# A change to a kernel

A Trainium2 kernel in Tile. Each change is traced through the code before it is run; then its result is given, and at the end why.

## The inputs

From the reference program:

~~~python
D_MODEL = 1024
BATCH = 1
SEQ = 256
DEPTH = 1
CHUNK = 64
N_META = 16
SSD_HEADS = 16
SSD_HEAD_DIM = 64
SSD_INNER = SSD_HEADS * SSD_HEAD_DIM
SSD_GROUPS = 4
SSD_STATE = 128
SSD_CONV = 4
SSD_CONV_DIM = SSD_INNER + 2 * SSD_GROUPS * SSD_STATE
DA_HEADS = 8
DA_HEAD_DIM = 64
DA_V_DIM = 2 * DA_HEAD_DIM
DA_QK_WIDTH = DA_HEADS * 2 * DA_HEAD_DIM
DA_V_WIDTH = DA_HEADS * DA_V_DIM
Q_BLOCK = 128
N_BRANCH = 2
IN_SIZES = (SSD_INNER, SSD_CONV_DIM, SSD_HEADS, DA_QK_WIDTH, DA_QK_WIDTH, DA_V_WIDTH, N_BRANCH * D_MODEL)
IN_COLS = SSD_INNER + SSD_CONV_DIM + SSD_HEADS + 2 * DA_QK_WIDTH + DA_V_WIDTH + N_BRANCH * D_MODEL
N_EXPERTS = 32
TOP_K = 4
D_FF = D_MODEL
SWIGLU_LIMIT = 7.0
SWIGLU_ALPHA = 1.702
MOE_BLOCK = 128
DEEPNORM_ALPHA = (2.0 * DEPTH) ** 0.25
DEEPNORM_BETA = (8.0 * DEPTH) ** -0.25
LN_EPS = 1e-5
RMS_EPS = 1e-6
kernel_name = "hybrid_ssd_diffattn_moe_streaming"
~~~

The reference program's inputs, by name, type and shape:

~~~text
x: float32 [1, 256, 1024]
meta_tokens: float32 [16, 1024]
ln_in_g: float32 [1024]
ln_in_b: float32 [1024]
w_in: float32 [1, 1024, 8208]
b_gate: float32 [1, 2048]
conv_w: float32 [1, 4, 2048]
conv_b: float32 [1, 2048]
dt_bias: float32 [1, 16]
a_log: float32 [1, 16]
d_skip: float32 [1, 16]
ssd_norm_w: float32 [1, 1024]
w_ssd_out: float32 [1, 1024, 1024]
lam_q1: float32 [1, 64]
lam_k1: float32 [1, 64]
lam_q2: float32 [1, 64]
lam_k2: float32 [1, 64]
subln_w: float32 [1, 128]
w_da_out: float32 [1, 1024, 1024]
w_out: float32 [1, 1024, 1024]
ln1_g: float32 [1, 1024]
ln1_b: float32 [1, 1024]
w_router: float32 [1, 1024, 32]
b_router: float32 [1, 32]
w_gate_up: float32 [1, 32, 1024, 2048]
b_gate_up: float32 [1, 32, 2048]
w_down: float32 [1, 32, 1024, 1024]
b_down: float32 [1, 32, 1024]
ln2_g: float32 [1, 1024]
ln2_b: float32 [1, 1024]
~~~

## The kernel

This version passes the check below. Parts that the changes do not touch are left out, as marked.

~~~python
import math
from contextlib import ExitStack
import concourse.bass as bass
import concourse.tile as tile
from concourse import mybir
from concourse.masks import make_identity
from concourse._compat import with_exitstack
F32 = mybir.dt.float32
F32R = mybir.dt.float32r
BF = mybir.dt.bfloat16
I32 = mybir.dt.int32
U32 = mybir.dt.uint32
AF = mybir.ActivationFunctionType
ALU = mybir.AluOpType
AX = mybir.AxisListType
ET = mybir.EngineType
PSUM = bass.MemoryType.PSUM
D = 1024
KD = D // 128
NM = 16
NB = 2
S = 256
T = NM + S
HS = 16
PH = 64
GR = 4
NH = 8
NE = 32
TOPK = 4
LN_EPS = 1e-5
RMS_EPS = 1e-6
ALPHA = 2.0 ** 0.25
LAM0 = 0.8 - 0.6 * math.exp(-0.0)
O_Z = 0
O_X = 1024
O_DT = 3072
O_Q = 3088
O_K = O_Q + 1024
O_V = O_K + 1024
O_G = O_V + 1024
# ... lines 41 to 48 left out
):
    nc = tc.nc
    V, A, G, TE = nc.vector, nc.scalar, nc.gpsimd, nc.tensor
    cp = ctx.enter_context(tc.tile_pool(name="cp", bufs=1))
    pg = ctx.enter_context(tc.tile_pool(name="pg", bufs=1))
    wk = ctx.enter_context(tc.tile_pool(name="wk", bufs=2))
    ps = ctx.enter_context(tc.tile_pool(name="ps", bufs=1, space=PSUM))
    def page(i, shape, dt, name):
        return pg.tile([128] + list(shape), dt, tag=i if isinstance(i, str) else f"pg{i}", name=name)
    def pj(shape, name):
        return ps.tile(shape, F32, tag="pj", name=name, bufs=4)
    def ax(shape, name):
        axn[0] += 1
        return ps.tile(shape, F32, tag=("ax", "pd")[axn[0] % 2 if front[0] else 0], name=name, bufs=2)
    axn, front = [0], [True]
    def row_bc(ap, n):
        return ap.to_broadcast([128, n])
# ... lines 66 to 68 left out
    def small(shape):
        n = math.prod(shape[1:])
        t = fc[0:shape[0], fcn[0]:fcn[0] + n]
        fcn[0] += n
        assert fcn[0] <= 2 * D
        if len(shape) == 3:
            t = t.rearrange("p (a b) -> p a b", a=shape[1])
        return t
    def scratch(*slots):
        w2n[0] += 1
        return w2[:, slots[w2n[0] % len(slots)], :]
    ident = cp.tile([128, 128], F32, name="ident")
# ... lines 81 to 84 left out
    G.affine_select(out=triu, in_=ones, pattern=[[1, 128]], compare_op=ALU.is_ge, fill=0.0,
                    base=0, channel_multiplier=-1)
    m1f = small([128, 128])
    G.affine_select(out=m1f, in_=ones, pattern=[[-1, 128]], compare_op=ALU.is_gt, fill=0.0,
                    base=0, channel_multiplier=1)
    m1r = cp.tile([128, 128], F32R, name="m1r", tag="m1")
    A.copy(m1r, m1f)
    trib = cp.tile([128, 2, 128], BF, name="trib", tag="tri")
    strib, onesb = trib[:, 0], trib[:, 1]
    V.tensor_sub(strib, triu, ident)
    V.memset(onesb, 1.0)
    iota0 = cp.tile([128, NE], F32, name="iota0")
    G.iota(iota0, pattern=[[1, NE]], base=0, channel_multiplier=0, allow_small_or_imprecise_dtypes=True)
    eye4 = cp.tile([128, NE], F32, name="eye4")
# ... lines 99 to 101 left out
    grp4 = cp.tile([128, 4], F32, name="grp4")
# ... lines 103 to 105 left out
    iota = cp.tile([128, 128], F32, name="iota")
    G.iota(iota, pattern=[[1, 128]], base=1, channel_multiplier=0, allow_small_or_imprecise_dtypes=True)
    def rsqrt(v, n, rows=128, name="r"):
        t = wk.tile([128, 16], F32, tag="rs_t", name=name + "t")[:rows, :n]
        r = wk.tile([128, 16], F32, tag="rs_r", name=name + "r", bufs=3)[:rows, :n]
# ... lines 111 to 123 left out
    def rsqrt_act(v, n, name, between=None):
        t = wk.tile([128, 16], F32, tag="rs_t", name=name + "t")[:, :n]
        r = wk.tile([128, 16], F32, tag="rs_r", name=name + "r", bufs=3)[:, :n]
        A.activation(t, v, AF.Sqrt)
        if between:
            between()
        V.reciprocal(r, t)
        V.tensor_mul(t, r, r)
        V.tensor_mul(t, t, v)
        V.tensor_scalar(r, r, -0.5, None, ALU.mult)
        V.scalar_tensor_tensor(r, t, -3.0, r, ALU.add, ALU.mult)
        return r
    def mm3(p, wh, wl, xh, xl, k, first, last):
        TE.matmul(p, wh, xh, start=first, stop=False)
        TE.matmul(p, wh, xl, start=False, stop=False)
        TE.matmul(p, wl, xh, start=False, stop=last)
    state = {"raw": 0, "half": 0}
    def fetch(src, name, at=None):
        i = state["raw"]
        state["raw"] += 1
        raw = page((0, 1, 6)[i % 3] if at is None else at, [src.shape[1], src.shape[2]], F32, f"wr_{name}")
        nc.sync.dma_start(raw, src)
        return raw, name
    def split_part(raw, name, s, E):
        h = raw.shape[1] // 2
        i = state["half"]
        state["half"] += 1
        hl = page(3 + i % 3, [2, h, raw.shape[2]], F32R, f"wh_{name}_{s}")
        r = raw[:, s * h:(s + 1) * h, :]
        A.copy(hl[:, 0], r)
        E.tensor_sub(hl[:, 1], r, hl[:, 0].bitcast(F32))
        return hl
    def stage(src, name, pool=False, at=None, raw=None):
        raw = raw or fetch(src, name, at)
        return [split_part(*raw, s, G if pool and s else V) for s in range(2)]
    def row(hl, k, cs):
        n = hl[0].shape[2]
        return hl[k // n][:, 0, k % n, cs], hl[k // n][:, 1, k % n, cs]
    def w_cols(w, c0):
        return w[0, :, c0:c0 + 256].rearrange("(k p) c -> p k c", p=128)
    def proj_t(w, c0, xh, xl, lo_t, n, evac, name, pool=False, acc_ps=None, parts=None):
        hl = parts or stage(w_cols(w, c0), name, pool)
        p = [(acc_ps or pj)([128, n], f"{name}_{j}") for j in range(2)]
        for k in range(KD):
            for j in range(2):
                mm3(p[j], *row(hl, k, slice(j * 128, (j + 1) * 128)),
                    xh[:, k, lo_t:lo_t + n], xl[:, k, lo_t:lo_t + n], k, k == 0, k == KD - 1)
        for j in range(2):
            evac(j, p[j])
    xt = page(7, [NB, D], F32, "xt")
    mt = page(15, [D], F32, "mt")[:NM]
    NV = 64 + 16 + 16 + 8 + 1
# ... lines 176 to 184 left out
    lamv = cp.tile([1, 4, 64], F32, name="lamv", tag="pb")
    gb = page(16, [2, D], F32, "gb0")
    hh = cp.tile([128, NB, D], F32, name="hh", tag="hh")
    hTh = pg.tile([128, KD, T], F32R, tag="d1", name="hTh")
    hTl = pg.tile([128, KD, T], F32R, tag="d2", name="hTl")
    hm = mt
    def rows(v):
        return v.rearrange("(t p) -> t p", p=128)
    early = {}
    with tc.manual_schedule(engines={ET.SP, ET.PE, ET.DVE, ET.Activation, ET.Pool}):
# ... lines 195 to 199 left out
        for cc in (4, 5):
# ... lines 201 to 217 left out
        mv3 = wk.tile([128, 3, 2], F32, tag="mv3", name="mv3", bufs=1)
        V.memset(mv3[:, 2, :], 1.0)
        ve3 = wk.tile([128, 3], F32, tag="ve3", name="ve3", bufs=1)
        for b in (0, 2, 1):
            src, nr = (xt[:, b, :], 128) if b < 2 else (mt, NM)
            sb_ = wk.tile([128, 2, 6], F32, tag="bst", name=f"bst{b}", bufs=3)[:nr]
# ... lines 224 to 239 left out
        p4 = [ps.tile([128, T], F32, tag="pd", name=f"xbc4_{j}", bufs=2) for j in range(2)]
        def turn_in(k):
            p = hp[k] = pj([128, T], f"hT{k}")
            TE.transpose(p[:, 0:NM], hm[:, k * 128:(k + 1) * 128], ident[:NM, :NM])
            for b in range(NB):
                TE.transpose(p[:, NM + b * 128:NM + (b + 1) * 128], hh[:, b, k * 128:(k + 1) * 128], ident)
        def scale_in(k):
            f, p = w2[:, k % 4, 0:T], hp[k]
            if k % 2:
                A.activation(f, p, AF.Identity, bias=vT3[:, 8 + k:9 + k], scale=vT3[:, k:k + 1])
            else:
                V.tensor_scalar(f, p, vT3[:, k:k + 1], vT3[:, 8 + k:9 + k], ALU.mult, ALU.add)
        def split_in(k):
            f = w2[:, k % 4, 0:T]
            A.copy(hTh[:, k, :], f)
            V.tensor_sub(hTl[:, k, :], f, hTh[:, k, :].bitcast(F32))
        def front4(k):
            for j in range(2):
                mm3(p4[j], *row(hl4, k, slice(j * 128, (j + 1) * 128)), hTh[:, k, :], hTl[:, k, :],
                    k, k == 0, k == KD - 1)
        LAG = 3
# ... lines 261 to 286 left out
        vT2 = cp.tile([128, 16], F32, name="vT2")
# ... lines 288 to 306 left out
    bct = pg.tile([128, 8, T], F32, tag="d4", name="bct")
    xst = pg.tile([128, 8, T], F32, tag="d5", name="xst")
    def xbc_chunk(cc):
        dst = (xst, 2 * cc) if cc < 4 else (bct, 2 * cc - 8)
        d = dst[0][:, dst[1]:dst[1] + 2, :]
        def evac(j, p):
            t = 2 * cc + j
            o = d[:, j, :]
            A.activation(o, p, AF.Identity, bias=vT[:, 64 + t:65 + t], scale=vT[:, 48 + t:49 + t])
            for s in range(1, 4):
                wc = vT[:, (3 - s) * 16 + t:(3 - s) * 16 + t + 1]
                V.scalar_tensor_tensor(o[:, s:], p[:, :T - s], wc, o[:, s:], ALU.mult, ALU.add)
        if cc == 4:
            for j in range(2):
                evac(j, p4[j])
        else:
            proj_t(w_in, O_X + cc * 256, hTh, hTl, 0, T, evac, f"xbc{cc}", pool=True,
                   parts=hl5 if cc == 5 else None)
        e = wk.tile([128, 2, T], F32, tag="sil", name=f"sil{cc}")
        A.activation(e, d, AF.Tanh)
        V.scalar_tensor_tensor(d, e, 1.0, d, ALU.add, ALU.mult)
    sz = page(9, [NB, D], F32, "sz")
    def z_chunk(cc):
        hl = stage(w_cols(w_in, O_Z + cc * 256), f"z{cc}")
        ps_ = [pj([128, 256], f"z{cc}_{b}") for b in range(NB)]
        for k in range(KD):
            for b in range(NB):
                sl = slice(NM + b * 128, NM + (b + 1) * 128)
                mm3(ps_[b], hTh[:, k, sl], hTl[:, k, sl], *row(hl, k, slice(0, 256)), k, k == 0, k == KD - 1)
        for b in range(NB):
            p = ps_[b]
            o = sz[:, b, cc * 256:(cc + 1) * 256]
            A.activation(o, p, AF.Tanh, scale=0.5)
            V.scalar_tensor_tensor(o, o, 1.0, p, ALU.add, ALU.mult)
    SS = {}
    def ssd_am(c):
        for nm, a in (("h", avh), ("l", avl)):
            t = page({"h": 7, "l": 8}[nm], [16, 128], F32R, f"am{nm}{c}")
            SS["am" + nm, c] = t
            G.tensor_tensor(t, triu[:, None, :].to_broadcast([128, 16, 128]),
                            a.bitcast(F32)[:, 1 + c, :, None].to_broadcast([128, 16, 128]), ALU.mult)
    def ssd_btok():
# ... lines 349 to 351 left out
        for g in range(GR):
            TE.transpose(p[:, g, :], bct[:, g, NM:NM + 128], ident)
        A.copy(bt, p)
        p2 = ax([128, GR, 128], "btm_ps")
        btm = bb[0:NM, 1]
        for g in range(GR):
            TE.transpose(p2[0:NM, g, :], bct[:, g, 0:NM], ident)
        V.tensor_copy(btm, p2[0:NM])
        SS["bt"], SS["btm"] = bt, btm
    def ssd_cb(c):
        p = ax([128, GR, 128], f"cb_ps{c}")
        sl = slice(NM + c * 128, NM + (c + 1) * 128)
        for g in range(GR):
            TE.matmul(p[:, g, :], bct[:, g, sl], bct[:, 4 + g, sl], start=True, stop=True)
        t = scratch(c).rearrange("p (g s) -> p g s", g=GR)
        V.tensor_tensor(t, p, triu[:, None, :].to_broadcast([128, GR, 128]), ALU.mult)
        SS["cb", c] = t
    def ssd_xs(half):
        if half == 0:
# ... lines 371 to 373 left out
            SS["xdd"], SS["xdm"] = xx[:, 0], xx[0:NM, 1]
        cs = slice(half * 512, (half + 1) * 512)
        hs = slice(half * 8, (half + 1) * 8)
        for c in range(NB):
            p = ax([128, 4, 128], f"xs_ps{half}{c}")
            for t in range(4):
                TE.transpose(p[:, t, :], xst[:, half * 4 + t, NM + c * 128:NM + (c + 1) * 128], ident)
            p8 = p.rearrange("p t (h e) -> p (t h) e", e=PH)
            V.tensor_tensor(SS["xdt"][:, c, cs].rearrange("p (h e) -> p h e", e=PH), p8,
# ... lines 383 to 389 left out
        for t in range(4):
            TE.transpose(p[0:NM, t, :], xst[:, half * 4 + t, 0:NM], ident)
        V.tensor_tensor(SS["xdm"][:, cs].rearrange("p (h e) -> p h e", e=PH),
                        p[0:NM].rearrange("p t (h e) -> p (t h) e", e=PH),
                        ddm[:, hs, None].to_broadcast([NM, 8, PH]), ALU.mult)
    def ssd_state(half):
        if half == 0:
            SS["pv"] = page(12, [NB, D], F32, "prev")
        cs = slice(half * 512, (half + 1) * 512)
        hs = slice(half * 8, (half + 1) * 8)
        p0 = ax([128, 512], f"s0_{half}")
        p1 = ax([128, 512], f"s1_{half}")
        for i in range(2):
            g = 2 * half + i
            gs_ = slice(g * 256, (g + 1) * 256)
            TE.matmul(p0[:, i * 256:(i + 1) * 256], SS["btm"][:, g, :], SS["xdm"][:, gs_], start=True, stop=True)
            TE.matmul(p1[:, i * 256:(i + 1) * 256], SS["bt"][:, g, :], SS["xdd"][:, gs_], start=True, stop=True)
        A.copy(SS["pv"][:, 0, cs], p0)
        q1 = SS["pv"][:, 1, cs]
        G.tensor_tensor(q1.rearrange("p (h e) -> p h e", e=PH),
# ... lines 410 to 412 left out
    def ssd_y(c, half):
        if c == 0 and half == 0:
            SS["y"] = page(13, [NB, D], F32, "y")
        cs = slice(half * 512, (half + 1) * 512)
        hs = slice(half * 8, (half + 1) * 8)
        yd = ax([128, 8, PH], f"yd{c}{half}")
        for i in range(2):
# ... lines 420 to 426 left out
            for h in range(4):
                hd = 4 * g + h
                TE.matmul(yd[:, 4 * i + h, :], w[:, h, :], SS["xdt"][:, c, hd * PH:(hd + 1) * PH],
                          start=True, stop=True)
        yo = ax([128, 8, PH], f"yo{c}{half}")
# ... lines 432 to 439 left out
    def ssd_norm(c):
        y = SS["y"][:, c, :]
        G.tensor_mul(y, y, sz[:, c, :])
        sq = sqt
        st = wk.tile([128, 4], F32, tag="sst", name=f"sst{c}")
        for g in range(GR):
            A.activation(sq, y[:, g * 256:(g + 1) * 256], AF.Square, accum_out=st[:, g:g + 1])
        V.tensor_scalar(st, st, 1.0 / 256.0, 4.0 * RMS_EPS, ALU.mult, ALU.add)
        r = rsqrt(st, 4, name=f"sn{c}")
        y4 = y.rearrange("p (g e) -> p g e", e=256)
        V.tensor_tensor(y4, y4, r[:, :, None].to_broadcast([128, 4, 256]), ALU.mult)
    def ssd_yT():
        yh = page(11, [KD, S], F32R, "yTh")
        yl = page(10, [KD, S], F32R, "yTl")
        for k in range(KD):
            p = ax([128, S], f"yT{k}")
            for c in range(NB):
                TE.transpose(p[:, c * 128:(c + 1) * 128], SS["y"][:, c, k * 128:(k + 1) * 128], ident)
            nw = vT[:, 96 + k:97 + k]
            A.activation(yh[:, k, :], p, AF.Identity, scale=nw)
            V.scalar_tensor_tensor(yl[:, k, :], p, nw, yh[:, k, :].bitcast(F32), ALU.mult, ALU.subtract)
        SS["yT"] = (yh, yl)
    AT = {}
    def k_chunk(cc):
        if cc == 0:
            AT["k"] = pg.tile([128, NH, T], F32, tag="d5", name="kT")
        def evac(j, p):
            A.copy(AT["k"][:, 2 * cc + j, :], p)
        proj_t(w_in, O_K + cc * 256, hTh, hTl, 0, T, evac, f"k{cc}")
    def q_chunk(cc):
        if cc % 2 == 0:
            t = page(7 + cc // 2, [4, 4, 128], F32, f"qbd{cc // 2}")
            AT["q", cc // 2] = t
            G.memset(t[0:64, :, :, 64:128], 0.0)
            G.memset(t[64:128, :, :, 0:64], 0.0)
        t = AT["q", cc // 2]
        def evac(j, p):
            hd = (2 * cc + j) % 4
            A.copy(t[0:64, hd, :, 0:64], p[0:64].rearrange("p (c q) -> p c q", q=64))
            A.copy(t[64:128, hd, :, 64:128], p[64:128].rearrange("p (c q) -> p c q", q=64))
        proj_t(w_in, O_Q + cc * 256, hTh, hTl, NM, S, evac, f"q{cc}")
    def v_chunk(cc):
# ... lines 482 to 486 left out
        vt = wk.tile([128, 2, T], F32, tag="sil", name=f"vT{cc}")
        def evac(j, p):
            A.copy(vt[:, j, :], p)
        proj_t(w_in, O_V + cc * 256, hTh, hTl, 0, T, evac, f"v{cc}")
        cs = slice(cc * 256, (cc + 1) * 256)
        for b in range(NB):
            p = ax([128, 256], f"vt_ps{cc}{b}")
            for j in range(2):
                TE.transpose(p[:, j * 128:(j + 1) * 128], vt[:, j, b * 128:(b + 1) * 128], ident)
            A.copy(AT["v"][:, b, cs], p)
        p = ax([128, 256], f"vt_ps{cc}m")
        for j in range(2):
            TE.transpose(p[0:NM, j * 128:(j + 1) * 128], vt[:, j, 256:T], ident)
        V.tensor_copy(AT["v2"][:, cs], p[0:NM])
    KE = [NM + 64, NM + 128, NM + 192, NM + 256]
    PO = [0, 128, 272, 528]
    PWID = 800
    def att_init():
        pt = page(12, [2, 1024], F32, "pbuf")
        AT["p"] = pt
        for i in range(2):
            G.memset(pt[:, i, KE[0]:128], 0.0)
            G.memset(pt[:, i, PO[2] + KE[2]:PO[2] + 256], 0.0)
        V.memset(AT["wx"][:, 0:2, :, 0:64], 0.0)
        AT["o"] = page(13, [NB, NH, 128], F32, "oda")
        AT["oss"] = small([128, NH, NB])
    def att_scores(h):
# ... lines 514 to 516 left out
        qb = AT["q", h // 4]
        sc = []
        for c in range(4):
            o = (0, KE[0], 0, KE[2])[c]
            s_ = (sA if c < 2 else sB)[:, o:o + KE[c]]
            TE.matmul(s_, qb[:, h % 4, c, :], AT["k"][:, h, 0:KE[c]], start=True, stop=True)
            sc.append(s_)
        mx = wk.tile([128, 4], F32, tag="mx", name=f"mx{h}")
        for c in range(4):
            V.tensor_reduce(mx[:, c:c + 1], sc[c], AX.X, ALU.max)
        V.tensor_scalar(mx, mx, -0.125, None, ALU.mult)
        sm = wk.tile([128, 4], F32, tag="sm", name=f"sm{h}")
        for c in range(4):
            A.activation(pt[:, PO[c]:PO[c] + KE[c]], sc[c], AF.Exp, bias=mx[:, c:c + 1], scale=0.125,
                         accum_out=sm[:, c:c + 1])
        AT["sm", h] = sm
    def att_out(h):
# ... lines 534 to 536 left out
        sd = wk.tile([128, 4, 64], F32, tag="sd", name=f"sd{h}")
        V.tensor_tensor(sd, eye2[:, None, :].to_broadcast([128, 4, 64]),
                        sm[:, :, None].to_broadcast([128, 4, 64]), ALU.mult)
        wp = ax([128, 512], f"wT_ps{h}")
        for c in range(4):
            TE.matmul(wp[:, c * 64:(c + 1) * 64], pt[:, PO[c]:PO[c] + 128], sd[:, c, :], start=True, stop=True)
        for c in (2, 3):
            TE.matmul(wp[:, 128 + c * 64:192 + c * 64], pt[:, PO[c] + 128:PO[c] + 256], sd[:, c, :],
                      start=True, stop=True)
        TE.matmul(wp[0:NM, 384:448], pt[:, PO[1] + 128:PO[1] + 144], sd[:, 1, :], start=True, stop=True)
        TE.matmul(wp[0:NM, 448:512], pt[:, PO[3] + 256:PO[3] + 272], sd[:, 3, :], start=True, stop=True)
        wt = scratch(0, 1, 2, 3)
        A.copy(wt[:, 0:384], wp[:, 0:384])
        wx = AT["wx"][:, h % 2]
        A.copy(wx[:, :, 64:128], wp[0:NM, 384:512].rearrange("p (a q) -> p a q", q=64))
        op = ax([128, 2, 128], f"o_ps{h}")
        v, v2 = AT["v"], AT["v2"]
        hs = slice(h * 128, (h + 1) * 128)
        TE.matmul(op[:, 0, :], wt[:, 0:128], v[:, 0, hs], start=True, stop=False)
        TE.matmul(op[:, 0, :], wx[:, 0, :], v[0:NM, 1, hs], start=False, stop=True)
# ... lines 557 to 561 left out
        for b in range(NB):
            A.activation(sq[:, 0:128], op[:, b, :], AF.Square, accum_out=AT["oss"][:, h, b:b + 1])
    def att_norm(hf):
        if hf == 0:
            AT["oh"] = page(10, [KD, S], F32R, "oTh")
            AT["ol"] = page(11, [KD, S], F32R, "oTl")
        hs = slice(hf * 4, (hf + 1) * 4)
        t = wk.tile([128, 4, NB], F32, tag="ont", name=f"ont{hf}")
        V.tensor_scalar(t, AT["oss"][:, hs, :], 1.0 / 128.0, RMS_EPS, ALU.mult, ALU.add)
# ... lines 571 to 574 left out
        for h in range(hf * 4, hf * 4 + 4):
            p = ax([128, S], f"oT{h}")
            for b in range(NB):
                TE.transpose(p[:, b * 128:(b + 1) * 128], AT["o"][:, b, h, :], ident)
            A.activation(AT["oh"][:, h, :], p, AF.Identity, scale=sub8)
            V.scalar_tensor_tensor(AT["ol"][:, h, :], p, sub8, AT["oh"][:, h, :].bitcast(F32),
                                   ALU.mult, ALU.subtract)
    GT = {}
    gd = page("acc", [KD, S], F32, "gd")
    def gate_chunk(cc):
        if cc == 0:
            GT["s"] = page(15, [KD, S], F32, "gs")
        def evac(j, p):
            t = 2 * cc + j
            o = GT["s"][:, t, :] if t < 8 else gd[:, t - 8, :]
            A.activation(o, p, AF.Tanh, bias=nbg[:, t:t + 1], scale=0.5)
        proj_t(w_in, O_G + cc * 256, hTh, hTl, NM, S, evac, f"g{cc}")
    def ssd_out(cc):
        def evac(j, p):
            o = GT["s"][:, 2 * cc + j, :]
            V.scalar_tensor_tensor(o, o, 1.0, p, ALU.add, ALU.mult)
        proj_t(w_ssd_out, cc * 256, *SS["yT"], 0, S, evac, f"so{cc}")
    MG = {}
    def da_out(cc):
        if cc == 0:
            MG["h"] = page(13, [KD, S], F32R, "mh")
            MG["l"] = page(16, [KD, S], F32R, "ml")
        def evac(j, p):
            t = 2 * cc + j
            o = gd[:, t, :]
            V.scalar_tensor_tensor(o, o, 1.0, p, ALU.add, ALU.mult)
            V.tensor_add(o, o, GT["s"][:, t, :])
            A.copy(MG["h"][:, t, :], o)
            V.tensor_sub(MG["l"][:, t, :], o, MG["h"][:, t, :].bitcast(F32))
        proj_t(w_da_out, cc * 256, AT["oh"], AT["ol"], 0, S, evac, f"do{cc}", acc_ps=ax)
    mix = []
    def mix_chunk(cc):
        if cc == 0:
            for b in range(NB):
                for n in range(2):
                    mix.append(pj([128, 512], f"mix{b}{n}"))
        hl = stage(w_out[0, cc * 256:(cc + 1) * 256, :].rearrange("(a p) c -> p a c", p=128), f"wo{cc}",
                       at=None)
# ... lines 618 to 620 left out
        for a, b, n in abn:
            k = 2 * cc + a
            sl = slice(b * 128, (b + 1) * 128)
            mm3(mix[2 * b + n], MG["h"][:, k, sl], MG["l"][:, k, sl], *row(hl, a, slice(n * 512, (n + 1) * 512)),
                k, k == 0, k == KD - 1)
    xbc_chunk(4)
# ... lines 627 to 633 left out
    A.activation(dtr, dps, AF.Identity, bias=dtb)
# ... lines 635 to 645 left out
    A.activation(su, su, AF.Exp, scale=-1.0)
# ... lines 647 to 658 left out
    avh = cp.tile([128, 3, 16], F32R, name="avh")
    avl = cp.tile([128, 3, 16], F32R, name="avl")
# ... lines 661 to 724 left out
    gb1 = pg.tile([128, 2, D], F32, tag="d2", name="gb1")
    nc.gpsimd.dma_start(gb1[:, 0, :], row_bc(ln1_g, D))
    nc.gpsimd.dma_start(gb1[:, 1, :], row_bc(ln1_b, D))
    wr = wk.tile([128, KD, NE], F32, tag="sd", name="wr")
    nc.gpsimd.dma_start(wr, w_router[0].rearrange("(k p) e -> p k e", p=128))
    br = cp.tile([128, NE], F32, name="br")
# ... lines 731 to 734 left out
    bgt = [wk.tile([96, D], BF, tag="sil", name=f"bgt{i}") for i in range(2)]
    for i in range(2):
        r_, o_ = bgr[:, i * D:(i + 1) * D], bgt[i]
        A.copy(o_, r_)
        V.tensor_sub(r_, r_, o_)
        for q in (1, 2):
            A.copy(o_[32 * q:32 * q + 32], r_[32 * q:32 * q + 32])
        V.tensor_sub(r_[64:96], r_[64:96], o_[64:96])
        A.copy(o_[64:96], r_[64:96])
    sel = cp.tile([96, NE], BF, name="sel")
    V.tensor_add(sel, ident[:96, 0:32], ident[:96, 32:64])
    V.tensor_add(sel, sel, ident[:96, 64:96])
    for cc in range(4):
        da_out(cc)
    for cc in range(3):
        mix_chunk(cc)
    h1 = hh
    wrg = cp.tile([128, KD, NE], F32, tag="pb", name="wrg")
    V.tensor_tensor(wrg, wr, vT2[:, 0:8, None].to_broadcast([128, KD, NE]), ALU.mult)
    h1T = pg.tile([128, KD, S], F32, tag="d1", name="h1T")
# ... lines 755 to 757 left out
    mv1 = wk.tile([128, 3, 2], F32, tag="mv3", name="mv1", bufs=1)[:, 0:NB]
    ve1 = wk.tile([128, 3], F32, tag="ve3", name="ve1", bufs=1)[:, 0:NB]
    lg = cp.tile([128, NB, NE], F32, name="lg")
    gt = cp.tile([128, NB, NE], F32, name="gt")
    cgb = gt
    lsc = wk.tile([128, 2], F32, tag="lsc", name="lsc", bufs=1)
    t8 = cp.tile([128, NB, 8], F32, name="t8")
    i8 = cp.tile([128, NB, 8], U32, name="i8")
    lsb = wk.tile([128, S], F32, tag="sd", name="lsb")
    bs1 = [wk.tile([128, 2, 6], F32, tag="bst", name=f"l1st{b}", bufs=3) for b in range(NB)]
    def residual(b, n):
        o = hh[:, b, n * 512:(n + 1) * 512]
        V.scalar_tensor_tensor(o, o, 2.0 * ALPHA, mix[2 * b + n], ALU.mult, ALU.add)
        V.bn_stats(bs1[b][:, n, :], o)
    def turn_res(b, q):
        p = pj([128, 4, 128], f"h1T{b}{q}")
        for j in range(4):
            k = 4 * q + j
            TE.transpose(p[:, j, :], hh[:, b, k * 128:(k + 1) * 128], ident)
        A.copy(h1T[:, 4 * q:4 * q + 4, b * 128:(b + 1) * 128], p)
    def logits(b, q):
        bs_ = slice(b * 128, (b + 1) * 128)
        for j in range(4):
            TE.matmul(lps[32 * j:32 * j + 32, bs_], wrg[:, 4 * q + j, :], h1T[:, 4 * q + j, bs_],
                      start=q == 0, stop=q == 1)
    with tc.manual_schedule(engines={ET.PE, ET.DVE, ET.Activation}):
        mix_chunk(3)
        A.activation(ve1, ident[:, 0:NB], AF.Sqrt)
        residual(0, 0)
        residual(0, 1)
# ... lines 788 to 791 left out
        for i, y_ in enumerate((8, 0)):
            for k in range(KD):
                q = 32 * (k % 4)
                TE.matmul(lps[q:q + 32, S + i:S + i + 1], wr[:, k, :], vT2[:, y_ + k:y_ + k + 1],
                          start=k < 4, stop=k >= 4)
        A.copy(lsc[:, 0:1], lps[:, S:S + 1])
        A.activation(lsc[:, 1:2], lps[:, S + 1:S + 2], AF.Copy, scale=-1.0)
        turn_res(1, 0)
# ... lines 800 to 810 left out
        r1 = rsqrt_act(ve1, NB, "r1")
        A.copy(lsb[:, 0:128], lps[:, 0:128])
        logits(1, 1)
        A.copy(lsb[:, 128:256], lps[:, 128:256])
        for b in range(NB):
            TE.matmul(lgp[:, b, :], lsb[:, b * 128:(b + 1) * 128], eye4, start=True, stop=True)
        for b in range(NB):
            V.scalar_tensor_tensor(lg[:, b, :], cgb[:, 1, :], mv1[:, b, 0:1], lgp[:, b, :], ALU.mult, ALU.add)
        V.scalar_tensor_tensor(ve1, mv1[:, :, 0], -1.0, r1, ALU.mult, ALU.mult)
        for b in range(NB):
            V.scalar_tensor_tensor(lg[:, b, :], lg[:, b, :], r1[:, b:b + 1], cgb[:, 0, :], ALU.mult, ALU.add)
        for b in range(NB):
            A.activation(h1[:, b, :], h1[:, b, :], AF.Identity, bias=ve1[:, b:b + 1], scale=r1[:, b:b + 1])
        for b in range(NB):
            V.max(t8[:, b, :], lg[:, b, :])
        for b in range(NB):
            V.max_index(i8[:, b, :], t8[:, b, :], lg[:, b, :])
        eq = cp.tile([128, NB, TOPK, NE], F32, tag="pb", name="eq")
        for b in range(NB):
            V.tensor_tensor(eq[:, b], iota0[:, None, :].to_broadcast([128, TOPK, NE]),
                            i8[:, b, 0:TOPK, None].to_broadcast([128, TOPK, NE]), ALU.is_equal)
    maskb = cp.tile([128, NB, NE], BF, name="maskb")
    with nc.allow_low_precision(reason="sums of at most one 1"):
        V.tensor_reduce(maskb, eq.rearrange("p b j e -> p b e j"), AX.X, ALU.add)
    pos = ax([128, NB, NE], "pos")
    TE.matmul(pos[:, 0, :], strib, maskb[:, 0, :], start=True, stop=True)
    TE.matmul(pos[:, 1, :], onesb, maskb[:, 0, :], start=True, stop=False)
    TE.matmul(pos[:, 1, :], strib, maskb[:, 1, :], start=False, stop=True)
    cnp = ax([1, NE], "cnp")
    TE.matmul(cnp, onesb[:, 0:1], maskb[:, 0, :], start=True, stop=False)
    TE.matmul(cnp, onesb[:, 0:1], maskb[:, 1, :], start=False, stop=True)
    posm = cp.tile([128, NB, NE], F32, name="posm")
    V.scalar_tensor_tensor(posm, pos, 1.0, maskb, ALU.add, ALU.mult)
    cnt = cp.tile([1, NE], I32, name="cnt")
    V.tensor_copy(cnt, cnp)
    cmf = cp.tile([1, 1], F32, name="cmf")
    V.tensor_reduce(cmf, cnp, AX.X, ALU.max)
    cmx = cp.tile([1, 1], I32, name="cmx")
    V.tensor_copy(cmx, cmf)
    nm1 = cp.tile([128, NB, 1], F32, name="nm1")
    gsum = cp.tile([128, NB], F32, name="gsum")
    gth = cp.tile([128, NB, NE], F32, name="gth")
    def gates():
        V.tensor_scalar(nm1, t8[:, :, 0:1], -1.0, None, ALU.mult)
        for b in range(NB):
            A.activation(gt[:, b, :], lg[:, b, :], AF.Exp, bias=nm1[:, b, :])
            V.scalar_tensor_tensor(gt[:, b, :], gt[:, b, :], 1.0, maskb[:, b, :], ALU.mult, ALU.mult,
                                   accum_out=gsum[:, b:b + 1])
        V.reciprocal(gsum, gsum)
        for b in range(NB):
            V.tensor_scalar(gt[:, b, :], gt[:, b, :], gsum[:, b:b + 1], None, ALU.mult)
        V.tensor_scalar(gth, gt, 0.5, None, ALU.mult)
    PGS = [9, "d4", "d5", 8, 7, "w2", "fc", 14, 12, 15, 10, 11, "acc", 6, 0, 1, 3, 4, 5]
    NS = len(PGS)
    PE_ = KD + KD // 2
    ES = 32
    GE = 128 // ES
    slot = {}
    def load_page(i, s=None):
        e, k = divmod(i, PE_)
        if e >= NE:
            return
        s = i % NS if s is None else s
        if s not in slot:
            slot[s] = page(PGS[s], [2, D], F32, f"ring{s}")
        t = slot[s]
        if k < KD:
            nc.sync.dma_start(t.rearrange("p u c -> p (u c)"), w_gate_up[0, e, k * 128:(k + 1) * 128, :])
        else:
            r = (k - KD) * 256
            w = w_down[0, e, r:r + 256, :].rearrange("(p a) c -> p a c", a=2)
            if i == NE * PE_ - 1:
                for a in range(2):
                    nc.sync.dma_start(t[:, a], w[:, a])
            else:
                nc.sync.dma_start(t, w)
    def weights(e, k):
        return slot[(e * PE_ + k) % NS]
    def follow(e, k):
        load_page(e * PE_ + k + NS)
    yrow = page(13, [2, D], F32, "yrow")
    G.memset(yrow[:, 1, :], 0.0)
    ext = page(16, [2 * D], F32, "ext")
    xTx = ext[:, 0:512].rearrange("p (k s) -> p k s", k=KD)
    oh = ext[:, 512:1024].rearrange("p (b s) -> p b s", b=NB)
    bdn, yx = ext[0:NE, 1024:2048], ext[0:64, 1024:2048]
    nc.scalar.dma_start(bdn, b_down[0])
    w1 = pg.tile([128, 2, KD, 128], F32, tag="d1", name="w1")
    pgb = [[cp.tile([128, 128], F32, name=f"pgb{i}{b}", tag=t) for b, t in enumerate(ts)]
           for i, ts in enumerate((("m1", "tri"), ("pgb10", "pgb11")))]
    pgx = cp.tile([128, NB, 128], F32, tag="pb", name="pgx")[0:64]
    pgx = [pgx[:, b] for b in range(NB)]
    ap = [[pj([128, 512], f"acc{b}{n}") for n in range(2)] for b in range(NB)]
    def pick_group(g):
        for i in range(2):
            for b in range(NB):
                V.tensor_tensor(oh[:, b, 128 * i:128 * i + 128].rearrange("p (a s) -> p a s", a=GE),
                                iota[:, None, ES * i:ES * i + ES].to_broadcast([128, GE, ES]),
                                posm[:, b, g * GE:(g + 1) * GE, None].to_broadcast([128, GE, ES]), ALU.is_equal)
    def pick(e, off, name):
        eo = wk.tile([128, NB, 64], F32, tag="sd", name=f"eo{name}")
        for b in range(NB):
            V.tensor_scalar(eo[:, b, :], iota[:, 0:64], float(off), posm[:, b, e:e + 1], ALU.add, ALU.is_equal)
        return eo
    def gather_group(name, ks, raw=False):
        for k0 in ks:
# ... lines 917 to 921 left out
            if raw:
                for j in range(2):
                    k = k0 + j
                    A.activation(w1[:, :, k, :], p[:, j, :].rearrange("p (i s) -> p i s", i=2), AF.Identity,
                                 bias=vT2[:, 8 + k:9 + k], scale=vT2[:, k:k + 1])
            else:
                A.copy(w1[:, :, k0:k0 + 2, :].rearrange("p i k s -> p k i s"),
                       p.rearrange("p k (i s) -> p k i s", i=2))
    def gather(eo, name):
        p = ax([128, KD, 64], f"xg{name}")
        for k in range(KD):
            for b in range(NB):
                TE.matmul(p[:, k, :], h1[:, b, k * 128:(k + 1) * 128], eo[:, b, :], start=b == 0, stop=b == 1)
        A.copy(xTx, p)
    def slots(oh, es, dst, name):
        m, n = oh.shape[2], es.stop - es.start
        pt = ax([128, S + 8], f"pt{name}")[0:m]
        for b in range(NB):
            TE.transpose(pt[:, b * 128:(b + 1) * 128], oh[:, b], ident)
        for b in range(NB):
            TE.matmul(pt[:, S:S + n], oh[:, b], gth[:, b, es], start=b == 0, stop=b == 1)
        gsl = wk.tile([128, 1], F32, tag="gsl", name=f"gsl{name}")[0:m]
        if n > 1:
            gd4 = wk.tile([128, GE], F32, tag="gd4", name=f"gd4{name}")
            V.scalar_tensor_tensor(gd4, pt[:, S:S + n], 1.0, grp4, ALU.mult, ALU.mult, accum_out=gsl)
        else:
            V.tensor_copy(gsl, pt[:, S:S + 1])
        for b in range(NB):
            A.activation(dst[b], pt[:, b * 128:(b + 1) * 128], AF.Copy, scale=gsl)
    def up32(e, k, w, p, x):
        for j in range(4):
            o = p[32 * j:32 * j + 32]
            if k == 0:
                for u in range(2):
                    TE.matmul(o[:, u, :], sel[:, e:e + 1].to_broadcast([96, 32]),
                              bgt[u][:, 256 * j:256 * j + 256], start=u == 0, stop=False)
            TE.matmul(o, x[:, k, :], w[:, :, 256 * j:256 * j + 256], start=False, stop=k == KD - 1)
    def act(p, co, t=None):
        gg, uu = hd[:, co:co + 256], hd[:, co + 256:co + 512]
        V.tensor_scalar(gg, p[:, 0, :], 7.0, None, ALU.min)
        if t is not None:
            A.activation(t, gg, AF.Tanh, scale=0.851)
        V.tensor_scalar(uu, p[:, 1, :], -7.0, 7.0, ALU.max, ALU.min)
        V.scalar_tensor_tensor(uu, uu, 1.0, gg, ALU.add, ALU.mult)
        if t is None:
            t = gg
            A.activation(t, gg, AF.Tanh, scale=0.851)
        V.scalar_tensor_tensor(uu, t, 1.0, uu, ALU.add, ALU.mult)
    def turn(co, name):
        p = ax([128, 2, 128], f"at{name}")
        for t in range(2):
            TE.transpose(p[:, t, :], hd[:, co + 256 + t:co + 512:2], ident)
        A.copy(hd[:, co:co + 256].rearrange("p (t s) -> p t s", t=2), p)
    def wps(shape, name):
        return ps.tile(shape, F32, tag="pd", name=name, bufs=2)
    def wps(shape, name):
        return ps.tile(shape, F32, tag="pd", name=name, bufs=2)
    def down32(k, w, p, co):
        at = hd[:, co:co + 256].rearrange("p (t s) -> p t s", t=2)
        for t in range(2):
            for j in range(4):
                TE.matmul(p[j * 32:(j + 1) * 32, :], at[:, t, k * 32:(k + 1) * 32],
                          w[:, t, j * 256:(j + 1) * 256], start=k == 0 and t == 0, stop=k == 3 and t == 1)
    def place(p, dst, r0):
        for j in range(4):
            o = dst[r0:r0 + 32, j * 256:(j + 1) * 256]
            if j * 32 == r0:
                A.copy(o, p[r0:r0 + 32, :])
            else:
                V.tensor_copy(o, p[j * 32:j * 32 + 32, :])
    def ups(e, parts, last):
        p = [wps([128, 2, 256], f"p{pt[4]}") for pt in parts]
        for k in range(KD):
            for pt, q in zip(parts, p):
                up32(e, k, weights(e, k), q, pt[0])
            if last:
                follow(e, k)
        for pt, q in zip(parts, p):
            act(q, pt[1], wk.tile([128, 256], F32, tag="sd", name=f"th{pt[4]}"))
    def downs(e, parts, last):
        for pt in parts:
            turn(pt[1], pt[4])
        p = [wps([128, 256], f"d{pt[4]}") for pt in parts]
        for k in range(KD // 2):
            for pt, q in zip(parts, p):
                down32(k, weights(e, KD + k), q, pt[1])
            if last:
                follow(e, KD + k)
        for pt, q in zip(parts, p):
            place(q, pt[2], pt[3])
    def combine(w, y, stop=False):
        for b in range(NB):
            for n in range(2):
                TE.matmul(ap[b][n], w[b], y[:, n * 512:(n + 1) * 512], start=False, stop=stop)
    def start_acc():
        gtp = ax([NE, S], "gtp")
        for b in range(NB):
            TE.transpose(gtp[:, b * 128:(b + 1) * 128], gt[:, b, :], ident)
        gT = wk.tile([NE, S], F32, tag="sd", name="gT")
        V.tensor_copy(gT, gtp)
        for b in range(NB):
            for n in range(2):
                TE.matmul(ap[b][n], gT[:, b * 128:(b + 1) * 128], bdn[:, n * 512:(n + 1) * 512], start=True, stop=False)
    def counts(e):
        return nc.values_load(cnt[0:1, e:e + 1], engines=(ET.PE, ET.DVE, ET.Activation, ET.SP), min_val=0, max_val=S)
    def arms(e, n, mark, tell):
        r0 = ES * (e % GE)
        pa = (w1[:, 0, :, r0:r0 + ES], 0, yrow[:, 0], r0, f"A{e}")
        pb_ = (w1[:, 1, :, r0:r0 + ES], 512, yrow[:, 1], r0, f"B{e}")
        pc = (xTx[:, :, 0:32], 1024, yx, 0, f"C{e}")
        pd_ = (xTx[:, :, 32:64], 1536, yx, 32, f"D{e}")
        with tc.If(n > 32, label=f"x{e}") as c1:
            with tc.If(n > 64) as c2:
                eo = pick(e, 64, f"{e}")
                gather(eo, f"x{e}")
                slots(eo, slice(e, e + 1), pgx, f"x{e}")
                ups(e, [pa, pb_], False)
                tell()
                with tc.If(n > 96) as c3:
                    ups(e, [pc, pd_], True)
                    mark()
                    downs(e, [pa, pb_], False)
                    downs(e, [pc, pd_], True)
                with c3.Else():
                    ups(e, [pc], True)
                    mark()
                    downs(e, [pa, pb_], False)
                    downs(e, [pc], True)
                combine(pgx, yx)
            with c2.Else():
                tell()
                ups(e, [pa, pb_], True)
                mark()
                downs(e, [pa, pb_], True)
        with c1.Else():
            tell()
            ups(e, [pa], True)
            mark()
            downs(e, [pa], True)
    front[0] = False
    for i in range(NS):
        load_page(i)
    cts = {}
    pick_group(0)
    with tc.manual_schedule(engines={ET.PE, ET.DVE, ET.Activation, ET.SP}):
        gather_group("0", range(0, 8, 2), raw=True)
        cts[0] = counts(0)
        gates()
        for E, b in ((V, 0), (G, 1)):
            E.tensor_mul(h1[:, b, :], h1[:, b, :], gb1[:, 0, :])
            E.tensor_add(h1[:, b, :], h1[:, b, :], gb1[:, 1, :])
        hd = page("d2", [2 * D], F32, "hd")
        for e in range(NE):
            g, el = divmod(e, GE)
            if e + 1 < NE:
                cts[e + 1] = counts(e + 1)
            n = cts.pop(e)
            m = cts.get(e + 1)
            if el == GE - 1 and e + 1 < NE:
                pick_group(g + 1)
            if e + 1 == NE:
                A.activation(gsum, ident[:, 0:NB], AF.Sqrt)
                gb2 = slot[NE * PE_ % NS]
                nc.gpsimd.dma_start(gb2[:, 0, :], row_bc(ln2_g, D))
                nc.gpsimd.dma_start(gb2[:, 1, :], row_bc(ln2_b, D))
            def mark(m=m, e=e):
                if e == 0:
                    start_acc()
                    V.memset(yx, 0.0)
            def tell(m=m, e=e):
                if m is not None:
                    tc.mark_branch_hint_location(f"x{e + 1}", hint=m > 32, engines=[ET.PE])
            arms(e, n, mark, tell)
            if el == GE - 1 and e + 1 < NE:
                gather_group(f"{g + 1}", range(0, 8, 2))
            if el == GE - 1 and e + 1 < NE or e == 0:
                for i in range(2):
                    if e:
                        combine(pgb[i], yrow[:, i])
                    h = g + 1 if e else 0
                    slots(oh[:, :, 128 * i:128 * i + 128], slice(h * GE, (h + 1) * GE), pgb[i], f"{'AB'[i]}{h}")
        combine(pgb[1], yrow[:, 1])
    def ln2(nm):
        st2 = wk.tile([128, 2, 6], F32, tag="bst", name=f"st2{nm}", bufs=3)
        mv2 = wk.tile([128, 3, 2], F32, tag="mv3", name=f"mv2{nm}", bufs=1)
        ve2 = wk.tile([128, 3], F32, tag="ve3", name=f"ve2{nm}", bufs=1)
        sm2 = wk.tile([128, 4], F32, tag="sm", name=f"sm2{nm}")
        nm2 = wk.tile([128, 4], F32, tag="mx", name=f"nm2{nm}")
        sq2 = wk.tile([128, 16], F32, tag="rs_t", name=f"sq2{nm}")
        q = [(b, n, h1[:, b, n * 512:(n + 1) * 512], slice(n * 512, (n + 1) * 512))
             for b in range(NB) for n in range(2)]
        def center(i):
            b, n, o, cs = q[i]
            A.activation(o, o, AF.Identity, bias=nm2[:, b:b + 1])
            G.tensor_mul(o, o, gb2[:, 0, cs])
        def last_mul():
            o, cs = q[3][2:]
            V.scalar_tensor_tensor(o, o, mv2[:, 1, 0:1], gb2[:, 0, cs], ALU.subtract, ALU.mult)
        for i in range(2):
            V.scalar_tensor_tensor(q[i][2], q[i][2], ALPHA, ap[0][i], ALU.mult, ALU.add, accum_out=sm2[:, i:i + 1])
        V.tensor_scalar(nm2[:, 0:1], sm2[:, 0:1], sm2[:, 1:2], -1.0 / D, ALU.add, ALU.mult)
        A.activation(w1[:, 0].rearrange("p k s -> p (k s)"), h1[:, 0, :], AF.Square, bias=nm2[:, 0:1],
                     accum_out=sq2[:, 0:1])
        for i in (2, 3):
            V.scalar_tensor_tensor(q[i][2], q[i][2], ALPHA, ap[1][i - 2], ALU.mult, ALU.add)
            V.bn_stats(st2[:, i - 2, :], q[i][2])
        center(0)
        center(1)
        V.bn_aggr(mv2[:, 1, :], st2)
        V.tensor_scalar(ve2[:, 0:1], sq2[:, 0:1], 1.0 / D, LN_EPS, ALU.mult, ALU.add)
        V.tensor_scalar(nm2[:, 1:2], mv2[:, 1, 0:1], -1.0, None, ALU.mult)
        V.tensor_scalar(ve2[:, 1:2], mv2[:, 1, 1:2], LN_EPS, None, ALU.add)
        r2 = rsqrt_act(ve2[:, 0:2], NB, f"r2{nm}", between=last_mul)
        center(2)
        for i in (0, 1, 3, 2):
            b, n, o, cs = q[i]
            V.scalar_tensor_tensor(o, o, r2[:, b:b + 1], gb2[:, 1, cs], ALU.mult, ALU.add)
            (nc.scalar if i % 2 else nc.sync).dma_start(out[0, b * 128:(b + 1) * 128, cs], o)
    engines = {ET.PE, ET.DVE, ET.Activation, ET.Pool, ET.SP}
    with tc.If(nc.values_load(cmx, min_val=0, max_val=S) <= 128) as c:
        with tc.manual_schedule(engines=engines):
            combine(pgb[0], yrow[:, 0], stop=True)
            ln2("a")
    with c.Else():
        combine(pgb[0], yrow[:, 0])
        for e in range(NE):
            with tc.If(nc.values_load(cnt[0:1, e:e + 1], min_val=0, max_val=S) > 128):
                for k in range(PE_):
                    load_page(e * PE_ + k, (NE * PE_ + 1 + k) % NS)
                for off in (128, 192):
                    nm = f"{e}o{off}"
                    eo = pick(e, off, nm)
                    gather(eo, f"x{nm}")
                    slots(eo, slice(e, e + 1), pgx, f"x{nm}")
                    p = [wps([128, 2, 256], f"p{nm}{i}") for i in range(2)]
                    for k in range(KD):
                        for i in range(2):
                            up32(e, k, slot[(NE * PE_ + 1 + k) % NS], p[i], xTx[:, :, 32 * i:32 * i + 32])
                    for i in range(2):
                        act(p[i], 512 * i)
                        turn(512 * i, f"{nm}{i}")
                    p = [wps([128, 256], f"d{nm}{i}") for i in range(2)]
                    for k in range(KD // 2):
                        for i in range(2):
                            down32(k, slot[(NE * PE_ + 1 + KD + k) % NS], p[i], 512 * i)
                    for i in range(2):
                        place(p[i], yx, 32 * i)
                    combine(pgx, yx)
        for t in pgx:
            V.memset(t, 0.0)
        combine(pgx, yx, stop=True)
        with tc.manual_schedule(engines=engines):
            ln2("b")
_INS = [
    "x", "meta_tokens", "ln_in_g", "ln_in_b", "w_in", "b_gate",
    "conv_w", "conv_b", "dt_bias", "a_log", "d_skip", "ssd_norm_w",
    "w_ssd_out", "lam_q1", "lam_k1", "lam_q2", "lam_k2", "subln_w",
    "w_da_out", "w_out", "ln1_g", "ln1_b", "w_router", "b_router",
    "w_gate_up", "b_gate_up", "w_down", "b_down", "ln2_g", "ln2_b",
]
_OUTS = [((1, 256, 1024), "float32")]
def kernel(**inputs):
# ... lines 1184 to 1188 left out
    for name in _INS:
        a = _np.ascontiguousarray(inputs[name])
        arrays[f"in_{name}_dram"] = a
        args.append(nc.dram_tensor(f"in_{name}_dram", a.shape, mybir.dt.from_np(a.dtype), kind="ExternalInput").ap())
    for i, (shape, dtype) in enumerate(_OUTS):
        dt = mybir.dt.from_np(_np.dtype(dtype))
        args.append(nc.dram_tensor(f"out_{i}_dram", shape, dt, kind="ExternalOutput").ap())
    with tile.TileContext(nc, schedule_with_timeline_sim=True) as tc:
        hybrid_trunk_kernel(tc, *args)
    r = _run(nc, [arrays], core_ids=[0])
    return r.results[0]["out_0_dram"]
~~~

## The check

Each version is built for the chip and then run in the instruction-level simulator with its race detector on. The run must end, and the outputs must be finite and agree with the reference within bounds. A version can fail by a data race, a semaphore race, a deadlock, NaN or inf, wrong values, a read of memory that it has not written, or a refusal by the build. The simulator fills memory that was never written with NaN and refuses most reads of bytes that still belong to an earlier tile. Tile gives a tile its slot at its first write; tiles of one tag take their slots in the order in which the code first writes them, while other ready work may be reordered; a deadlock over slots is found when the kernel is built.

## Change 1, to the kernel above

~~~diff
--- before.py
+++ after.py
@@ -866,6 +866,20 @@
     ES = 32
     GE = 128 // ES
     slot = {}
+    erow = {}
+    ordr = []
+    rk = cp.tile([96, NE], F32, name="rk")
+    G.memset(rk, float(NE - 11))
+    imp = dict(channel_multiplier=0, allow_small_or_imprecise_dtypes=True)
+    G.iota(rk[:, 0:4], pattern=[[1, 4]], base=0, **imp)
+    G.iota(rk[:, 4:19:3], pattern=[[1, 5]], base=4, **imp)
+    G.iota(rk[:, 5:19:3], pattern=[[-2, 5]], base=31, **imp)
+    G.iota(rk[:, 6:19:3], pattern=[[-2, 5]], base=30, **imp)
+    G.iota(rk[:, 19:31:3], pattern=[[2, 4]], base=9, **imp)
+    G.iota(rk[:, 20:31:3], pattern=[[2, 4]], base=10, **imp)
+    G.iota(rk[:, 21:31:3], pattern=[[1, 4]], base=17, **imp)
+    def row(e):
+        return bass.ds(erow[e], 1) if e in erow else slice(e, e + 1)
     def load_page(i, s=None):
         e, k = divmod(i, PE_)
         if e >= NE:
@@ -875,10 +889,10 @@
             slot[s] = page(PGS[s], [2, D], F32, f"ring{s}")
         t = slot[s]
         if k < KD:
-            nc.sync.dma_start(t.rearrange("p u c -> p (u c)"), w_gate_up[0, e, k * 128:(k + 1) * 128, :])
+            nc.sync.dma_start(t.rearrange("p u c -> p (u c)"), w_gate_up[0, row(e), k * 128:(k + 1) * 128, :].rearrange("e p c -> (e p) c"))
         else:
             r = (k - KD) * 256
-            w = w_down[0, e, r:r + 256, :].rearrange("(p a) c -> p a c", a=2)
+            w = w_down[0, row(e), r:r + 256, :].rearrange("e (p a) c -> (e p) a c", a=2)
             if i == NE * PE_ - 1:
                 for a in range(2):
                     nc.sync.dma_start(t[:, a], w[:, a])
@@ -1022,6 +1036,49 @@
         for b in range(NB):
             for n in range(2):
                 TE.matmul(ap[b][n], gT[:, b * 128:(b + 1) * 128], bdn[:, n * 512:(n + 1) * 512], start=True, stop=False)
+    def reorder():
+        ordr.append(cp.tile([1, NE], I32, tag="lg", name="ordr"))
+        sc = ext[0:96, 256:512]
+        key, P, tmp = (sc[:, 32 * i:32 * i + 32] for i in range(3))
+        kc, rank, ec = (sc[:, 128 + i:129 + i] for i in range(3))
+        cc = sc[0:NE, 131:132]
+        pT, gT = ext[0:NE, 0:256], hd[0:NE, 1024:1280]
+        on = wk.tile([128, 96], BF, tag="sd", name="on")
+        V.memset(on, 1.0)
+        c = ax([96, 2, NE], "cnb")
+        p = ax([NE, 2, S], "posT")
+        for b in range(NB):
+            TE.matmul(c[:, 0, :], on, maskb[:, b, :], start=b == 0, stop=b == 1)
+        for b in range(NB):
+            TE.matmul(c[0:NE, 1, 0:1], maskb[:, b, :], on[:, 0:1], start=b == 0, stop=b == 1)
+        for b in range(NB):
+            TE.transpose(p[:, 0, b * 128:(b + 1) * 128], posm[:, b, :], ident)
+        for b in range(NB):
+            TE.transpose(p[:, 1, b * 128:(b + 1) * 128], gth[:, b, :], ident)
+        A.copy(pT, p[:, 0, :])
+        A.copy(gT, p[:, 1, :])
+        V.scalar_tensor_tensor(key, c[:, 0, :], float(NE), iota0[0:96], ALU.mult, ALU.subtract)
+        V.tensor_scalar(key[:, 0:4], iota0[0:96, 0:4], -1.0, 1e6, ALU.mult, ALU.add)
+        V.scalar_tensor_tensor(tmp, key, 1.0, sel, ALU.mult, ALU.mult, accum_out=kc)
+        V.scalar_tensor_tensor(tmp, iota0[0:96], 1.0, sel, ALU.mult, ALU.mult, accum_out=ec)
+        V.scalar_tensor_tensor(tmp, key, kc, on[0:96, 0:NE], ALU.is_gt, ALU.mult, accum_out=rank)
+        V.tensor_scalar(P, rk, rank, None, ALU.is_equal)
+        V.tensor_copy(cc, c[0:NE, 1, 0:1])
+        V.tensor_copy(sel, P)
+        r = ax([1, 2, NE], "ordp")
+        TE.matmul(r[:, 1, :], ec[0:NE], P[0:NE], start=True, stop=True)
+        TE.matmul(r[:, 0, :], cc, P[0:NE], start=True, stop=True)
+        q = ax([128, 2, NB, NE], "posp")
+        for b in range(NB):
+            TE.matmul(q[:, 0, b, :], pT[:, b * 128:(b + 1) * 128], P[0:NE], start=True, stop=True)
+        for b in range(NB):
+            TE.matmul(q[:, 1, b, :], gT[:, b * 128:(b + 1) * 128], P[0:NE], start=True, stop=True)
+        V.tensor_copy(ordr[0], r[:, 1, :])
+        V.tensor_copy(cnt, r[:, 0, :])
+        V.tensor_copy(posm, q[:, 0])
+        V.tensor_copy(gth, q[:, 1])
+    def place_row(e):
+        erow[e] = nc.values_load(ordr[0][0:1, e:e + 1], engines=(ET.SP,), min_val=0, max_val=NE - 1)
     def counts(e):
         return nc.values_load(cnt[0:1, e:e + 1], engines=(ET.PE, ET.DVE, ET.Activation, ET.SP), min_val=0, max_val=S)
     def arms(e, n, mark, tell):
@@ -1075,6 +1132,8 @@
             g, el = divmod(e, GE)
             if e + 1 < NE:
                 cts[e + 1] = counts(e + 1)
+            if GE <= e + 2 < NE:
+                place_row(e + 2)
             n = cts.pop(e)
             m = cts.get(e + 1)
             if el == GE - 1 and e + 1 < NE:
@@ -1100,6 +1159,8 @@
                         combine(pgb[i], yrow[:, i])
                     h = g + 1 if e else 0
                     slots(oh[:, :, 128 * i:128 * i + 128], slice(h * GE, (h + 1) * GE), pgb[i], f"{'AB'[i]}{h}")
+            if e == 1:
+                reorder()
         combine(pgb[1], yrow[:, 1])
     def ln2(nm):
         st2 = wk.tile([128, 2, 6], F32, tag="bst", name=f"st2{nm}", bufs=3)
@@ -1146,6 +1207,8 @@
         combine(pgb[0], yrow[:, 0])
         for e in range(NE):
             with tc.If(nc.values_load(cnt[0:1, e:e + 1], min_val=0, max_val=S) > 128):
+                if e >= GE:
+                    place_row(e)
                 for k in range(PE_):
                     load_page(e * PE_ + k, (NE * PE_ + 1 + k) % NS)
                 for off in (128, 192):
~~~

### Trace

1. The diff in order.
 - Setup: dict `erow`, list `ordr`, a new `cp` tile `rk` [96, 32] F32 filled by one `G.memset` and seven `G.iota`, and a second `def row`.
 - `load_page`: the DRAM index `e` becomes `row(e)`, with a rearrange that folds the size-1 axis.
 - `reorder()`: uses `ext` columns 0:512, `hd[0:32, 1024:1280]`, one "sd" tile, four "ax" tiles and a tile on tag "lg". It rewrites `sel`, `cnt`, `posm`, `gth`.
 - `place_row(e)`: SP register load from `ordr[0]`.
 - Main loop: `place_row(e + 2)` for 4 <= e+2 < 32, and `reorder()` after `e == 1`.
 - Overflow arm: `place_row(e)` for e >= 4.

2. Does the second `row` break the first one, `row(hl, k, cs)`? Closures bind late, so any later call of `proj_t`, `z_chunk`, `front4` or `mix_chunk` would get the one-argument form. The last printed caller is `mix_chunk(3)`, above `PGS`. Later weight products use `weights(e, k)` or `slot[...]` and never `row(hl...)`. Only `load_page` calls the new one, with one argument.

3. Is `rk` a permutation? Columns 0..3 hold 0..3. Slice `4:19:3` is 4,7,10,13,16 (five), values 4..8. `5:19:3` is 5,8,11,14,17, values 31,29,27,25,23. `6:19:3` is 6,9,12,15,18, values 30,28,26,24,22. `19:31:3` is 19,22,25,28, values 9,11,13,15. `20:31:3` is 20,23,26,29, values 10,12,14,16. `21:31:3` is 21,24,27,30, values 17..20. Column 31 keeps `NE - 11` = 21. The values 0..31 each occur once and the slice lengths match the patterns.

4. Keys and ranks. `c[:, 0, :]` is [96, 32], ones times `maskb`: expert counts on every row. `key` = 32*count - id, between -31 and 8188, all distinct. Columns 0..3 become 1e6 - id, exact in fp32, so these rank 0..3. `sel` is the identity on rows 0..31 repeated three times, so `kc` and `ec` are the row's own key and id. `rank` counts keys above `kc`, giving 0..31. `P[r, pos]` is 1 where `rk[pos]` equals the rank of expert r mod 32: one 1 per column in each third, and the identity for positions 0..3.

5. Permuted data. `r[:, 1, :]` = ec^T P gives the expert id per position; `r[:, 0, :]` gives its count. `pT` is `posm` transposed, so `pT^T P` is `posm` by position; `gth` likewise. With one-hot columns the sums have one nonzero term. `sel` becomes P, so `sel[:, e:e + 1]` in `up32` picks the bias rows of the expert at position e from all three thirds of `bgt`. The down bias comes from `gt` and `bdn` in `start_acc`, run at e == 0; it covers all experts in original order and is not permuted.

6. Does any user mix orders around the switch? Positions 0..3 are unchanged, so group 0's `oh`, `pgb` and `w1` stay valid. `pick_group(1)` runs at e = 3, after `reorder`, and sees the permuted `posm`; `slots` for h = 1 takes permuted `gth`. `counts(2)` was loaded at e = 1 from the old `cnt`, `counts(3)` at e = 2 from the new one; both have the same values. The expert order is consistent everywhere.

7. Weight prefetch. `follow(e, k)` loads page 12e + k + 19. At e = 1 pages 31..42 belong to experts 2 and 3: not in `erow`, so static. At e = 2 pages 43..54 reach position 4 from page 48, and `place_row(4)` runs at the top of e = 2. At e = 3 pages 55..66 use 4 and 5; `place_row(5)` has run. A middle trip e = 15: pages 199..210, positions 16 and 17, where 17 is loaded at the top of 15. At e = 29 position 31 is loaded, the last one; pages 367..378 belong to 30 and 31. At e = 30 pages from 384 on give e' = 32 and return. No register is missing, and each load stands outside the arms' Ifs that use it.

8. Deadlock? SP at e = 2 waits for DVE's write of `ordr`. That needs the PE work of e = 1, whose pages 12..23 were issued at the start (0..18) and during e = 0 (19..30). No part of `reorder` needs an SP load issued after its wait. Inside `reorder`, PE makes `c` and `p`; Activation copies `pT` and `gT`; DVE forms P; PE makes `r` and `q`; DVE copies out. There is no cycle.

9. PSUM. `front[0]` is False, so `ax` uses tag "ax" with two bufs. `r` takes a slot that `c` or `p` leaves; `c`'s last read `V.tensor_copy(cc, c[0:NE, 1, 0:1])` comes before it in program order. `p` is read by the two `A.copy`, which also come before `r` and `q` in program order. `p` is 2*256*4 = 2048 bytes, exactly one bank. In `c` the first accumulation closes (`stop=b == 1`) before the second start clears the bank's bits, and the Trainium skill's PSUM page says a start clears bits and not data. No group stays open across another's start.

10. Scratch. `sc` ends at column 512, while `oh` starts there and `yx`/`bdn` at 1024. `pT` is 0:256, disjoint from `sc`. All of it is the `xTx` area, rewritten by `gather` before each read. `hd[0:32, 1024:1280]` is the region of part C, which `act` rewrites before it reads it. `key`, P, `tmp`, `kc`, `ec`, `rank` and `cc` are each written before use; `key[:, 0:4]` is overwritten before it is read. `on` is 192 bytes in an "sd" slot that already fits [8, 32] F32.

11. Tag "lg": is `lg` still live when `ordr` takes its slot? Its last reader is `gates()`, ahead of the expert loop. `ordr` is first written at the end of `reorder`. `rk` adds 128 data bytes per partition; the total cannot be formed from the printed lines.

12. Operand rules. Every DVE operand in `reorder` starts at partition 0, so the skill's different-quadrant hazard does not arise. Each takes at most one PSUM tensor. GpSimd touches only SBUF. Matmul pairs are bf16 with bf16 or fp32 with fp32, K and starts matching. DVE float-to-int copies of whole numbers already serve `cnt`.

13. WAR on `cnt`: `counts(2)` is read by four sequencers and DVE then rewrites `cnt`. The loads are traced reads of a tile, and Tile tracks sequencers as processors of their own, so the write waits for them. `sel`, `posm` and `gth` have PE and DVE readers inside Ifs, tracked the same way.

14. DMA form. `w_gate_up[0, row(e), ...]` is [1, 128, 2048], folded to [128, 2048]; `w_down` becomes [128, 2, 1024]. Both match their destinations. Folding a size-1 axis loses no address, though whether the builder's rearrange accepts it with a register offset is not visible. The bound 0..31 is inside the tensor.

15. Overflow arm: `cmx` is order-free, `cnt`, `posm` and `gth` are by position, and `place_row(e)` reloads the register inside the same If before `load_page`. Positions 0..3 stay static, except that none of them is in `erow`, so `row(e)` gives the slice.

16. Weighing: no fault is established. The riskiest new access is the register-indexed weight load for position e+2, closed by `if GE <= e + 2 < NE: place_row(e + 2)` ahead of `arms`. What remains is the builder's acceptance of the folded dynamic slice, and space. The forecast is a pass.

Verdict before the run: it passes the check (chance of passing: 82 in 100).

### Result

The version passed the check. It also gave the right result on a Trainium2 chip.

## Why change 1 passed

A near version deadlocked:

~~~text
DeadlockException: Deadlock detected!
Tile pgb01_3885 (needed by I-4934, InstActivation from kernel.py::954) is waiting for a slot of tag 'tri' of pool 'cp' (bufs=1); all of that tag's slots are held by trib_79.
If the tiles on a line above must be live at the same time, raise bufs= for their tag or give some of them another tag.
  line 1255, in kernel: with tile.TileContext(nc, schedule_with_timeline_sim=True) as tc:
~~~

From that version to this one (the hunks that bear on the fault; 2 others are left out):

~~~diff
--- before.py
+++ after.py
@@ -1028,24 +1038,18 @@
                 TE.matmul(ap[b][n], gT[:, b * 128:(b + 1) * 128], bdn[:, n * 512:(n + 1) * 512], start=True, stop=False)
     def reorder():
+        ordr.append(cp.tile([1, NE], I32, tag="lg", name="ordr"))
         sc = ext[0:96, 256:512]
-        key, rk, P, tmp = (sc[:, 32 * i:32 * i + 32] for i in range(4))
+        key, P, tmp = (sc[:, 32 * i:32 * i + 32] for i in range(3))
         kc, rank, ec = (sc[:, 128 + i:129 + i] for i in range(3))
         cc = sc[0:NE, 131:132]
         pT, gT = ext[0:NE, 0:256], hd[0:NE, 1024:1280]
-        G.memset(rk, float(NE - 11))
-        imp = dict(channel_multiplier=0, allow_small_or_imprecise_dtypes=True)
-        G.iota(rk[:, 0:4], pattern=[[1, 4]], base=0, **imp)
-        G.iota(rk[:, 4:19:3], pattern=[[1, 5]], base=4, **imp)
-        G.iota(rk[:, 5:19:3], pattern=[[-2, 5]], base=31, **imp)
-        G.iota(rk[:, 6:19:3], pattern=[[-2, 5]], base=30, **imp)
-        G.iota(rk[:, 19:31:3], pattern=[[2, 4]], base=9, **imp)
-        G.iota(rk[:, 20:31:3], pattern=[[2, 4]], base=10, **imp)
-        G.iota(rk[:, 21:31:3], pattern=[[1, 4]], base=17, **imp)
+        on = wk.tile([128, 96], BF, tag="sd", name="on")
+        V.memset(on, 1.0)
         c = ax([96, 2, NE], "cnb")
         p = ax([NE, 2, S], "posT")
         for b in range(NB):
-            TE.matmul(c[:, 0, :], onesb[:, 0:96], maskb[:, b, :], start=b == 0, stop=b == 1)
-        for b in range(NB):
-            TE.matmul(c[0:NE, 1, 0:1], maskb[:, b, :], onesb[:, 0:1], start=b == 0, stop=b == 1)
+            TE.matmul(c[:, 0, :], on, maskb[:, b, :], start=b == 0, stop=b == 1)
+        for b in range(NB):
+            TE.matmul(c[0:NE, 1, 0:1], maskb[:, b, :], on[:, 0:1], start=b == 0, stop=b == 1)
         for b in range(NB):
             TE.transpose(p[:, 0, b * 128:(b + 1) * 128], posm[:, b, :], ident)
@@ -1058,5 +1062,5 @@
         V.scalar_tensor_tensor(tmp, key, 1.0, sel, ALU.mult, ALU.mult, accum_out=kc)
         V.scalar_tensor_tensor(tmp, iota0[0:96], 1.0, sel, ALU.mult, ALU.mult, accum_out=ec)
-        V.scalar_tensor_tensor(tmp, key, kc, onesb[0:96, 0:NE], ALU.is_gt, ALU.mult, accum_out=rank)
+        V.scalar_tensor_tensor(tmp, key, kc, on[0:96, 0:NE], ALU.is_gt, ALU.mult, accum_out=rank)
         V.tensor_scalar(P, rk, rank, None, ALU.is_equal)
         V.tensor_copy(cc, c[0:NE, 1, 0:1])
~~~

`reorder()` needs a block of ones to count tokens per expert, and it runs after `if e == 1:`. The old ones, `onesb`, are `trib[:, 1]`, held in the single slot of `cp` tag `tri`. `pgb[0][1]` (`pgb01`) uses the same tag. Its first write is in `slots(...)` at e == 0, through `A.activation(dst[b], ...)`. That write needs `trib` released, so every reader of `trib` must come earlier. In the unchanged kernel the last printed readers are the `pos` and `cnp` matmuls, ahead of the expert loop.

The near version read `onesb` in `reorder()`, after that write. `trib` could not be released before `pgb01` was written, while its later readers stood behind that write in the manually ordered streams. The message names this pair: `pgb01_3885` waits for the slot of `tri` held by `trib_79`.

This version writes `on = wk.tile([128, 96], BF, tag="sd", name="on")` with `V.memset(on, 1.0)` and uses it in both count matmuls and the rank instruction. No reader of `trib` then follows the write of `pgb01`. The rule, that a slot passes on only after the old tile's last access, comes from the message and Tile's release scheme. The reused tag `lg` obeys it: `gates()` holds the last printed read of `lg`, before `ordr` is written.

The trace in hindsight. The forecast rested on steps 8 to 11, which cleared the engine cycle, PSUM slots, scratch bytes and tag `lg`. Step 11 applied the deciding rule to `lg`; step 10 only sized `on` (96 × 2 = 192 bytes), and no step asked why `onesb` was avoided or followed tag `tri`. Step 16 placed the main risk in the register-indexed load instead. The recounts of `rk` and of pages 31..42, 43..54, 199..210 and 367..378 hold. Step 13 assumed how value loads are tracked, and step 14 left open the folded dynamic slice; the pass settles that the build accepts that slice and that space suffices. No run shown establishes that the overflow arm of step 15 was taken.

To carry over. When a late routine is added to a kernel whose constants share a bufs=1 tag with later tiles, check each constant it reads against the first write of the next tile on that tag, as with `onesb` and `pgb01`.
